# A change to a kernel

A Trainium2 kernel in raw Bass. Each change is traced through the code before it is run; then its result is given, and at the end why.

## The inputs

From the reference program:

~~~python
D_MODEL = 1024
BATCH = 1
SEQ = 1024
DEPTH = 2
DEC_BATCH = 8
DEC_SEQ = 16
PAST_LEN = 256
CHUNK = 64
HGRN_BLOCK = 16
N_AB = (DEPTH + 1) // 2
N_C = DEPTH // 2
H_A = 8
HD_A = 64
W_A = H_A * HD_A
LORA_W = 64
LORA_A = 64
LORA_G = 128
A_COLS = 3 * W_A + LORA_W + LORA_A + LORA_G
A_SPLITS = (W_A, 2 * W_A, 3 * W_A, 3 * W_A + LORA_W, 3 * W_A + LORA_W + LORA_A)
LNX_EPS = 64e-5
H_B = 16
HD_B = 64
W_B = H_B * HD_B
G_B = 2
N_B = 128
CONV_W = 4
XBC = W_B + 2 * G_B * N_B
B_COLS = W_B + XBC + H_B
IN_AB = A_COLS + B_COLS
MIX_AB = W_A + W_B
H_C = 8
DK_C = 128
DV_C = 128
W_C = H_C * DK_C
IN_C = 4 * W_C
D_FF = -(-8 * D_MODEL // (3 * 256)) * 256
kernel_name = 'rwkv7_mamba2_hgrn2_streaming_encoder_step'
~~~

## The kernel

This version passes the check below. Parts that the changes do not touch are left out, as marked.

~~~python
import math
from contextlib import ExitStack, contextmanager
import concourse.bass as bass
from concourse import mybir
F32 = mybir.dt.float32
F32R = mybir.dt.float32r
ACT = mybir.ActivationFunctionType
ALU = mybir.AluOpType
ds = bass.ds
P = 128
D = 1024
KD = D // P
TP = 1024
# ... lines 14 to 16 left out
NT = T // P
NTP = TP // P
# ... lines 19 to 21 left out
BLK = 16
NB = P // BLK
# ... lines 24 to 52 left out
def bc(ap, axis, n):
    ap = ap.unsqueeze(axis)
    shape = list(ap.shape)
    shape[axis] = n
    return ap.to_broadcast(shape)
class Phase:
# ... lines 59 to 66 left out
    def sb(self, name, shape, dt=F32):
        return self.ctx.enter_context(self.nc.sbuf_tensor(f"{self.name}_{name}", shape, dt))
    def ps(self, name, shape):
        return self.ctx.enter_context(self.nc.psum_tensor(f"{self.name}_{name}", shape, F32))
    def sems(self, names):
        new = [self.nc.alloc_semaphore(f"{self.name}_{n}") for n in names.split()]
        self.own_sems += new
        return new
    def block(self):
        return self.ctx.enter_context(self.nc.Block())
def prologue(nc, g, A):
    KS = 2
    PER = KD // KS
    with Phase(nc, "pro") as ph:
        w = ph.sb("w", [P, PER, KS, QW])
        rows = ph.sb("rows", [P, GW])
# ... lines 83 to 146 left out
        def _(pool):
# ... lines 148 to 152 left out
            def keep(view, base, mult, pattern, op=ALU.is_ge, fill=0.0):
                then(nc.gpsimd.affine_select(out=view, in_=view, compare_op=op, fill=fill, base=base,
                                             pattern=pattern, channel_multiplier=mult))
# ... lines 156 to 267 left out
        ins = nc.tensor.matmul(out[32 * u:32 * u + SEQS, :], g.scT[:, k, :], w[:, u * GW:(u + 1) * GW],
                               start=(k == 0), stop=(k == KD - 1))
    return ins
def add_bias(nc, g, quad, turned):
    at = quad * 16
# ... lines 273 to 277 left out
    at = ROW_A["norm_ffn_w" if which else "norm_mix_w"] + layer * KD
# ... lines 279 to 285 left out
        self.rows = ph.sb("ada_rows", [P, GW])
# ... lines 287 to 346 left out
class Norm:
    def __init__(self, nc, g, ph, ring, layer, which, sq, tail=True, room=None):
# ... lines 349 to 373 left out
        def products(u, ks, chunks, before=None):
# ... lines 375 to 421 left out
        for at, n in shifts:
# ... lines 423 to 426 left out
        for at, n in shifts:
# ... lines 428 to 430 left out
    def normed(self, dve, s, u, pieces, rows=P):
# ... lines 432 to 440 left out
    def shift_samples(self, out, u, rows=P):
        return self.nc.vector.tensor_tensor(out, out, bc(self.bias[0:rows, u, 1:SEQS], 2, LS), ALU.add)
    def take(self, dve, s, u, out, rows=P):
# ... lines 444 to 454 left out
        self.raw_in, self.hi_half, self.split, self.mult, self.used = (names[i:i + 2] for i in range(0, 10, 2))
        self.held, self.half_split = names[10], names[11:]
    def load(self, sp, s, u, kt, src, at, cols=P):
        if is_zero(s) and u == 0:
            return
        at = reg(sp, at)
# ... lines 461 to 500 left out
    def multiply(self, pe, s, u, kt, xH, xL, before=None, rows=P, wide=False, by_half=False, ks=None, passed=None):
# ... lines 502 to 513 left out
        ins = self.products(u, kt, ks, range(NCH), xH, xL, parts, rows, wide, passed)
        if ks[-1] == kt - 1:
            ins.then_inc(self.mult[u], 1)
    def products(self, u, kt, ks, chunks, xH, xL, before=None, rows=P, wide=False, passed=None):
# ... lines 518 to 548 left out
def project_gates(nc, g, weights):
    n_steps = NC_ // 2
    with Phase(nc, "in_c") as ph:
        ring = Ring(nc, g, ph, KD)
        acc, mult, used = ring.acc, ring.mult, ring.used
# ... lines 554 to 572 left out
        def _(pool):
# ... lines 574 to 583 left out
            def keep(view, base, mult, pattern):
                then(nc.gpsimd.affine_select(out=view, in_=view, compare_op=ALU.is_ge, fill=0.0, base=base,
                                             pattern=pattern, channel_multiplier=mult))
# ... lines 587 to 653 left out
        def _(dve):
            stt = nc.vector.scalar_tensor_tensor
# ... lines 656 to 678 left out
def project_mixers(nc, g, A):
# ... lines 680 to 682 left out
    with Phase(nc, "in_ab") as ph:
        ring = Ring(nc, g, ph, KD)
        acc, mult, used = ring.acc, ring.mult, ring.used
# ... lines 686 to 791 left out
        def _(dve):
            tt, stt = nc.vector.tensor_tensor, nc.vector.scalar_tensor_tensor
# ... lines 794 to 899 left out
        add = GatedAdd(nc, g, ph, ring, gate, sq[:, :])
# ... lines 901 to 973 left out
class Mixed:
    def __init__(self, nc, g, ph, layer, which, groups, out1, out2, room, room2, tail=True):
# ... lines 976 to 980 left out
        self.S = ph.sb("S", [P, 2, HALF, P])
# ... lines 982 to 1000 left out
        (self.p1_copied, self.u2_copied, self.u3_copied, self.c11_done, self.c12_half, self.c12_done, self.c22_done,
         self.c21_done, self.near1, self.near2, self.far1_out, self.far2_out, self.far1_added, self.far2_added) = ph.sems(
# ... lines 1003 to 1018 left out
        tt, S = self.nc.gpsimd.tensor_tensor, self.S
# ... lines 1020 to 1028 left out
        tt, S = self.nc.gpsimd.tensor_tensor, self.S
# ... lines 1030 to 1034 left out
        copy, at = self.nc.scalar.copy, CH - NS * LS
# ... lines 1036 to 1040 left out
        low, S = self.low, self.S
# ... lines 1042 to 1053 left out
        low, S = self.low, self.S
# ... lines 1055 to 1065 left out
    def product(self, slot, bank, x, start=True, stop=True, n=CH, before=None):
# ... lines 1067 to 1077 left out
    def far(self, slot, bank, half, first, before=None):
# ... lines 1079 to 1095 left out
        mixed(3, BY, B21, before=lambda k: pe.wait_ge(self.b_lo, HALF + k + 1)).then_inc(self.p2_mm, 1)
        pe.wait_ge(self.samples_ready, 1)
        far(2, BFAR1, 0, True, before=lambda k: pe.wait_ge(self.h_lo, k + 1)).then_inc(self.far1a_mm, 1)
        far(3, BFAR1, 1, False, before=lambda k: pe.wait_ge(self.h_lo, HALF + k + 1)).then_inc(self.far1_mm, 1)
# ... lines 1100 to 1105 left out
        mixed(2, BZ, T1, before=lambda k: pe.wait_ge(self.t_lo, k // 2 + 1)).then_inc(self.p5_mm, 1)
# ... lines 1107 to 1112 left out
        mixed(2, BV, B22, before=lambda k: pe.wait_ge(self.b_lo, 2 * HALF + k + 1)).then_inc(self.p3_mm, 1)
        pe.wait_ge(self.c11_done, 1)
        mixed(0, BY, T4, before=lambda k: pe.wait_ge(self.t_lo, 5 + k // 2)).then_inc(self.p4_mm, 1)
# ... lines 1116 to 1150 left out
    def scaled(self, out, src, k, signal):
        self.nc.scalar.activation(out, src, ACT.Copy, scale=self.sc[:, k, 0:1]).then_inc(signal, 1)
# ... lines 1153 to 1169 left out
    def act_first(self, act):
        nc, g, high, S = self.nc, self.g, self.high, self.S
# ... lines 1172 to 1174 left out
        def weigh(n, c):
            for k in range(HALF):
                ins = nc.scalar.activation(self.diffs[n][:, k, :], g.xT[:, k, c * CH:(c + 1) * CH], ACT.Copy,
                                           scale=self.sc[:, k, 0:1])
            ins.then_inc(self.diff_half, 1)
        def log_sum(c):
            act.wait_ge(self.sums_mm, c + 1)
            nc.scalar.activation(self.rstd[:, c * CH:(c + 1) * CH], self.acc[:, BSUM + c % 2, 0:CH], ACT.Ln,
                                 bias=g.eps[:, 0:1], scale=1.0 / D).then_inc(self.ln_done, 1)
# ... lines 1184 to 1224 left out
        nc.scalar.activation(self.rstd[:, :], self.rstd[:, :], ACT.Exp, scale=-0.5).then_inc(self.rstd_done, 1)
# ... lines 1226 to 1234 left out
        high, S = self.high, self.S
# ... lines 1236 to 1271 left out
    def dve_first(self, dve):
        tt, ms, at = self.nc.vector.tensor_tensor, self.ms, CH - NS * LS
        diff, diff2 = self.diffs
        tt(ms.rearrange("p k (s t) -> p k s t", t=LS), self.g.xT[:, :, TP:T].rearrange("p k (s t) -> p k s t", t=LS),
           bc(self.sc[:, :, 1:SEQS], 3, LS), ALU.mult).then_inc(self.ms_step, 1)
# ... lines 1277 to 1309 left out
        v, tt = self.out[0][:, CH:2 * CH], self.nc.vector.tensor_tensor
# ... lines 1311 to 1321 left out
        tt, out = self.nc.vector.tensor_tensor, self.out[1]
# ... lines 1323 to 1329 left out
    def take_far(self, dve, j, n):
        tt, out, bank = self.nc.vector.tensor_tensor, self.out[n], (BFAR1, BFAR2)[n]
        out_done, bias = (self.far1_out, self.far2_out)[n], self.bias[:, n, :]
        dve.wait_ge((self.far1_mm, self.far2_mm)[n], j + 1)
        tt(out[:, 2 * CH:T], self.acc[:, bank, 0:CH], self.rstd[:, 2 * CH:T], ALU.mult)
        self.nc.vector.tensor_copy(bias, self.acc[:, bank, CH:CH + SHIFTS]).then_inc(out_done, 1)
        dve.wait_ge(out_done, j + 1)
        v = out[:, TP:T].rearrange("p (s t) -> p s t", t=LS)
        tt(v, v, bc(bias[:, 1:SEQS], 2, LS), ALU.add).then_inc((self.far1_added, self.far2_added)[n], 1)
def ffn(nc, g, A, layer, following=None):
# ... lines 1340 to 1344 left out
    with Phase(nc, f"ffn{layer}") as ph:
# ... lines 1346 to 1352 left out
        silu_done, multiplied, hidden_done, stored = ph.sems("silu_done multiplied hidden_done stored")
        (u_in0, u_in1, u_hi, u_lo, down_in0, down_in1, down_hi, down_lo, down_mm, down_used, added, squared, sum_done) = ph.sems(
# ... lines 1355 to 1497 left out
        def _(dve):
            tt, stt = nc.vector.tensor_tensor, nc.vector.scalar_tensor_tensor
# ... lines 1500 to 1560 left out
def write_y(nc, g, weight, y_prompt, y_sample):
    with Phase(nc, "out") as ph:
        RING, BANKS = 4, 3
        rows = ph.sb("rows", [P, RING, D])
# ... lines 1565 to 1569 left out
        w_in, sq_done, summed, ln_done, rstd_done, turned, scaled = ph.sems(
            "w_in sq_done summed ln_done rstd_done turned scaled")
        outs = ph.sems("out0 out1 out2 out3")
# ... lines 1573 to 1577 left out
        def _(act):
# ... lines 1579 to 1581 left out
            nc.scalar.activation(rstd[:, :], ss[:, 0:NT], ACT.Ln, bias=g.eps[:, 0:1], scale=1.0 / D).then_inc(ln_done, 1)
            act.wait_ge(ln_done, 1)
            nc.scalar.activation(rstd[:, :], rstd[:, :], ACT.Exp, scale=-0.5).then_inc(rstd_done, 1)
# ... lines 1585 to 1612 left out
        def _(sp):
            sp.dma_start(w_row[:, :], weight.rearrange("(o n) -> o n", o=1).to_broadcast([P, D])).then_inc(w_in, 16)
            for t in range(NT):
                sp.wait_ge(scaled, t + 1)
                sp.dma_start(yp[t] if t < NTP else ys, rows[:, t % RING, :]).then_inc(outs[t % RING], 16)
# ... lines 1618 to 1622 left out
    def at(self, n, k=None):
# ... lines 1624 to 1631 left out
    def wait(self, sem, n=1, k=None):
# ... lines 1633 to 1643 left out
HA, HDA = 8, 64
PAIRS = HA // 2
SUB = 64
def rwkv_tiles(nc, g, A, S, S_samples):
    with Phase(nc, "rwkv") as ph:
# ... lines 1649 to 1671 left out
        dec = ph.sb("dec", [P, 3, PAIRS, NB])
        tanh_in = ph.sb("tanh_in", [HDA, P])
        v_tok, b_tok, k_tok = (ph.sb(n, [P, 2, PAIRS, 2, HDA]) for n in ("v_tok", "b_tok", "k_tok"))
# ... lines 1675 to 1688 left out
        bank = ph.ps("bank", [P, 8, BANK])
        (loaded0, loaded1, weights_in, lora_in, lora_mm, sig_done, a_done,
         gl_done, kk_done, kk2_done, ss_mm, kk_max, kk_ln, kinv_done, kkn_done, c_done, cprev_done, exps_done, am1, am2,
         kmod_done, ba_done, rk1, rk_done, dec_done, ar_done, tilde_done, bonus_mm, bonus_done) = ph.sems(
# ... lines 1693 to 1695 left out
        (masks_done, gram_mm, A_mm, gram_k_mm, gram_out, A_out, gram_k_out, T0_done, S1_mm, S1_out, S2_mm, S2_out,
# ... lines 1697 to 1699 left out
         out_done, states_set, RT_mm, RT_out, e_done, gl_mm, rows_in, rows_mm, states_in) = ph.sems(
# ... lines 1701 to 1706 left out
        LAST = NT - 1
# ... lines 1708 to 1732 left out
        def _(act):
# ... lines 1734 to 1762 left out
            def take_gl(u):
                act.wait_ge(gl_mm, u + 1)
                if u >= 3:
                    act.wait_ge(out_done, u - 2)
# ... lines 1767 to 1778 left out
            def exps(u):
# ... lines 1780 to 1782 left out
                nc.scalar.activation(kk2[:, :, :], kk2[:, :, :], ACT.Exp, scale=-0.5).then_inc(kinv_done, 1)
                act.wait_ge(c_done, u + 1)
                if u:
                    act.wait_ge(dec_done, u)
# ... lines 1787 to 1789 left out
                nc.scalar.activation(sig[:, :, :], sig[:, :, :], ACT.Exp, scale=-KAPPA).then_inc(exps_done, 1)
            def take_o(c):
                act.wait_ge(OS_mm, c + 1)
                if c:
                    act.wait_ge(out_done, c)
# ... lines 1795 to 1799 left out
            def norm(c):
# ... lines 1801 to 1804 left out
                nc.scalar.activation(sq[:, :, :], sq[:, :, :], ACT.Exp, scale=-0.5).then_inc(rs_done, 1)
# ... lines 1806 to 1812 left out
            for t in range(-1, NT + 1):
# ... lines 1814 to 1832 left out
                if c == LAST:
                    act.wait_ge(RT_mm, 1)
                    act.wait_ge(out_done, c)
# ... lines 1836 to 1854 left out
        def _(pool):
# ... lines 1856 to 1893 left out
            def gates(u):
                pool.wait_ge(a_done, u + 1)
                pool.wait_ge(loaded[u % 2], 16 * (u // 2) + 16)
                tt(kmod[:, :, :], a_[:, :, :], bc(col("k_a"), 2, P), ALU.mult).then_inc(am1, 1)
                pool.wait_ge(am1, u + 1)
                tt(kmod[:, :, :], kmod[:, :, :], bc(one_minus_ka[:, :], 2, P), ALU.add).then_inc(am2, 1)
# ... lines 1900 to 1907 left out
                copy(dec[:, u % 3, :, 0:P // blk], ends).then_inc(dec_done, 1)
# ... lines 1909 to 1911 left out
        def _(dve):
            tt, stt = nc.vector.tensor_tensor, nc.vector.scalar_tensor_tensor
            nc.vector.memset(S[:, 0, :, :], 0.0).then_inc(S_done, 1)
            def mask_grams(t, first):
                b = t % 2
                mb, mk = (mask_16, mask_16) if t == LAST else (mask_b, mask_k)
                if first:
                    for q in range(2):
                        dve.wait_ge(gram_mm, t + 1)
                        tt(gram_b[:, b, q, :, :, :].rearrange("p j a c -> p j (a c)"),
                           bank[:, q, :].rearrange("p (j c) -> p j c", c=2 * SUB),
                           bc(mb[:, :, :].rearrange("p a c -> p (a c)"), 1, PAIRS), ALU.mult).then_inc(gram_out, 1)
                        dve.wait_ge(A_mm, t + 1)
                        n = 1 if t == LAST else 3
                        tt(A_low[:, q, 0:n, :, :], bc(four(bank[:, 4 + q, 0:4 * SUB]), 1, n),
                           bc(mask_A[:, 0:n, :], 2, PAIRS), ALU.mult).then_inc(A_out, 1)
                    return
                for q in range(2):
                    dve.wait_ge(gram_k_mm, t + 1)
                    tt(gram_k[:, b, q, :, :, :].rearrange("p j a c -> p j (a c)"),
                       bank[:, 2 + q, :].rearrange("p (j c) -> p j c", c=2 * SUB),
                       bc(mk[:, :, :].rearrange("p a c -> p (a c)"), 1, PAIRS), ALU.mult).then_inc(gram_k_out, 1)
# ... lines 1934 to 1947 left out
            def new_state(c, s):
# ... lines 1949 to 1952 left out
                dve.wait_ge(dec_done, c + 1)
                tt(dst, dst, bc(dec[:, c % 3, :, s], 2, HDA), ALU.mult).then_inc(S_done, 1)
            def keys(u):
                dve.wait_ge(loaded[u % 2], 16 * (u // 2) + 16)
                tt(kk[:, :, :], k_(u), bc(col("k_k"), 2, P), ALU.mult).then_inc(kk_done, 1)
# ... lines 1958 to 1965 left out
            def decay(u):
                dve.wait_ge(ss_mm, u + 1)
# ... lines 1968 to 1989 left out
            def bonus_v(u):
                dve.wait_ge(bonus_mm, u + 1)
                if u >= 3:
                    dve.wait_ge(out_done, u - 2)
                tt(flat(bonus[:, u % 3, :, :]), bank[:, 2, :], flat(v_(u)), ALU.mult).then_inc(bonus_done, 1)
            def add_o(c):
# ... lines 1996 to 1998 left out
                tt(v, v, bank[:, 2:4, 0:4 * SUB].rearrange("p s (j c) -> p s j c", c=SUB), ALU.add).then_inc(o_done, 1)
# ... lines 2000 to 2005 left out
            def finish(c):
                dve.wait_ge(rs_done, c + 1)
                for j in range(PAIRS):
                    ins = stt(o_[:, j, :], o_[:, j, :], col("lnx_w")[:, j:j + 1], sq[:, j, :], ALU.mult, ALU.mult)
                ins.then_inc(normed, 1)
                dve.wait_ge(normed, c + 1)
# ... lines 2012 to 2014 left out
                tt(g.act[:, 0:PAIRS, c * P:(c + 1) * P], o_[:, :, :], gl[:, c % 3, :, :], ALU.mult).then_inc(out_done, 1)
# ... lines 2016 to 2025 left out
            def sample_new_states():
                dve.wait_ge(dec_done, NT)
                for i in range(4):
# ... lines 2029 to 2032 left out
                    tt(v, v, bc(dec[:, LAST % 3, :, 2 * i:2 * i + 2], 3, HDA), ALU.mult).then_inc(S_done, 1)
# ... lines 2034 to 2092 left out
            dve.wait_ge(out_done, NT)
            dve.wait_ge(S_done, 2 * LAST + 5)
        @block.tensor
        def _(pe):
# ... lines 2097 to 2122 left out
            def square_sum(u):
# ... lines 2124 to 2126 left out
                mm(bank[:, 6, :], g.ones64[:, :], flat(kk2[:, :, :]), start=True, stop=True).then_inc(ss_mm, 1)
            def bonus_sum(u):
                pe.wait_ge(rk_done, u + 1)
                pe.wait_ge(sig_done, u + 1)
                if u >= 2:
                    pe.wait_ge(o_done, u - 1)
                mm(bank[:, 2, :], g.ones64[:, :], flat(k_(u)), start=True, stop=True).then_inc(bonus_mm, 1)
            def grams(t):
# ... lines 2135 to 2137 left out
                if t:
                    pe.wait_ge(R_done, 2 * t)
                    pe.wait_ge(T5_done, 2 * t)
                    if t >= 2:
                        pe.wait_ge(o_done, t - 1)
# ... lines 2143 to 2220 left out
            def state_rows(c, s):
                pe.wait_ge(S_done, 2 * c + s + 1)
# ... lines 2223 to 2254 left out
            def outputs(c):
# ... lines 2256 to 2267 left out
                if c < LAST:
                    pe.wait_ge(S_done, 2 * c + 3)
# ... lines 2270 to 2307 left out
            def sample_update(parts):
                c = LAST
                pe.wait_ge(e_done, 2)
                if parts[-1] > 1:
                    pe.wait_ge(o_done, NT)
# ... lines 2313 to 2325 left out
            def mean(c):
                pe.wait_ge(o_done, c + 1)
# ... lines 2328 to 2406 left out
def between(nc, g, A, rw_S, rw_S_samples, early, decays, rwkv_out, shift_out, conv_out):
    with Phase(nc, "between") as ph:
# ... lines 2409 to 2417 left out
        (dt_in, y_done, abs_done, ea, e_done, l_done, dt_done, la_done, dtT, tok_done,
         seq_done, dec_mm, seq_mm, piece, piece_out, rwkv_stored, stored) = ph.sems(
# ... lines 2420 to 2422 left out
        tok, dec, dec_seq = decays.tok, decays.dec, decays.dec_seq
# ... lines 2424 to 2445 left out
        def _(act):
# ... lines 2447 to 2455 left out
            nc.scalar.activation(dt_e, dt_e, ACT.Exp, scale=-1.0).then_inc(e_done, 1)
# ... lines 2457 to 2470 left out
        def _(dve):
            tt, stt = nc.vector.tensor_tensor, nc.vector.scalar_tensor_tensor
# ... lines 2473 to 2475 left out
            stt(dt_e, dt_y, -1.0, dt_y, ALU.mult, ALU.max).then_inc(abs_done, 1)
            dve.wait_ge(l_done, 1)
            stt(dt_raw, dt_y, 0.0, dt_e, ALU.max, ALU.add).then_inc(dt_done, 1)
# ... lines 2479 to 2485 left out
            tt(la_seq[:, :, :], bc(tok[:, 1, NTP, :], 1, NB), bc(g.blockmask[:, :], 2, HB), ALU.mult).then_inc(seq_done, 1)
        @block.tensor
        def _(pe):
# ... lines 2489 to 2524 left out
            mm(pd[:, 0, 0:NB * HB], g.ones[:, :], la_seq[:, :, :].rearrange("p b h -> p (b h)"),
               start=True, stop=True).then_inc(seq_mm, 1)
            pieces(N_RW + 2, PIECES)
class Decays:
    def __init__(self, nc, ctx):
        sb = lambda name, shape: ctx.enter_context(nc.sbuf_tensor(name, shape, F32))
        self.tok = sb("mb_tok", [P, 2, NT, HB])
        self.dec = sb("mb_dec", [P, (2 * NT + NTP) * HB])
        self.dec_seq = sb("mb_dec_seq", [P, NB, HB])
    def of(self, kind, t):
        at = ({"start": 0, "end": NT, "whole": 2 * NT}[kind] + t) * HB
        return self.dec[:, at:at + HB]
def first_mixers_of(nc, g, A, rwkv_out, shift_out, conv_out, ssm_out):
    with ExitStack() as outer:
        keep = lambda name, shape: outer.enter_context(nc.sbuf_tensor(name, shape, F32))
        shared = keep("mixer_shared", [P, (4 + NS) * PAIRS * HDA])
# ... lines 2541 to 2543 left out
        S, S_samples = keep("mb_S", [P, 2, WB]), keep("mb_S_samples", [P, NS, WB])
        decays = Decays(nc, outer)
        xbc = keep("mb_xbc", [P, 2, NXBC, P])
# ... lines 2547 to 2555 left out
def columns_of(g, j0, j1, t):
    at = slice(HALO + t * P, HALO + (t + 1) * P)
    return g.pT[j0 * P:j1 * P, :].rearrange("(j p) c -> p j c", p=P)[:, :, at]
def mamba_tiles(nc, g, A, S, S_samples, decays, shared, xbc, first_x, states_in, ssm_out, following):
    with Phase(nc, "mamba") as ph:
        rows = xbc[:, :, :, :].rearrange("p u j c -> p (u j c)").rearrange("p (r c) -> p r c", c=WB)
# ... lines 2562 to 2572 left out
        bank = ph.ps("bank", [P, 8, BANK])
        (x_in0, x_in1, z_in, mask_set, RL_done, xT, xd_done, CB_mm, CB_done, B_out, seg_mm, seg_out, att_done, xde_done,
         inter_mm, intra_mm, y1_done, y2_done, st_mm, S_scaled, S_done, yT, skip_done, yz_done, sq_done, ss_mm, var_ln,
         rs_done, out_done, Ce_done, xde_split, seq_scaled, seq_T, seq_in, last_T, last_out) = ph.sems(
            "x_in0 x_in1 z_in mask_set RL_done xT xd_done CB_mm CB_done B_out seg_mm seg_out att_done xde_done "
            "inter_mm intra_mm y1_done y2_done st_mm S_scaled S_done yT skip_done yz_done sq_done ss_mm var_ln "
            "rs_done out_done Ce_done xde_split seq_scaled seq_T seq_in last_T last_out")
        stored = ph.sems("out0 out1 out2")
        x_in = (x_in0, x_in1)
        block = ph.block()
        LAST = NT - 1
# ... lines 2584 to 2586 left out
        heads = lambda i: slice(GH * i, GH * i + GH)
# ... lines 2588 to 2591 left out
        def _(sp):
            for u in range(NT):
                if u >= 2:
                    sp.wait_ge(skip_done, u - 1)
                    sp.wait_ge(inter_mm, u - 1)
# ... lines 2597 to 2600 left out
            for i in range(SEQS):
# ... lines 2602 to 2605 left out
                if i == NS - 1:
                    sp.wait_ge(st_mm, NTP + NS)
# ... lines 2608 to 2611 left out
        def _(act):
            nc.scalar.preload_act_table_set("natural_log_exp_and_others")
            def spread_decays(u, half):
# ... lines 2615 to 2617 left out
                for h in range(half * GH, half * GH + GH):
                    ins = nc.scalar.activation(RL[:, h, :], mask[:, :], ACT.Identity, scale=decays.tok[:, 1, u, h:h + 1])
# ... lines 2620 to 2625 left out
            def take_seg(u, i):
# ... lines 2627 to 2629 left out
                nc.scalar.activation(att[:, i * QH:(i + 1) * QH, :].rearrange("p h l -> p (h l)"), bank[:, i % 2, :],
                                     ACT.Exp, scale=-1.0).then_inc(seg_out, 1)
# ... lines 2632 to 2634 left out
            def root(t):
                act.wait_ge(ss_mm, t + 1)
                if t:
                    act.wait_ge(out_done, t)
                nc.scalar.activation(rs[:, :, :].rearrange("p g c -> p (g c)"), bank[:, sums_at(t), 0:256], ACT.Ln,
                                     bias=g.eps[:, 1:2], scale=1.0 / (WB // 2)).then_inc(var_ln, 1)
                act.wait_ge(var_ln, t + 1)
                nc.scalar.activation(rs[:, :, :], rs[:, :, :], ACT.Exp, scale=-0.5).then_inc(rs_done, 1)
# ... lines 2643 to 2693 left out
        def _(dve):
            tt, stt = nc.vector.tensor_tensor, nc.vector.scalar_tensor_tensor
            nc.vector.memset(S[:, 0, :], 0.0).then_inc(S_done, 1)
            def inter(t):
                dve.wait_ge(inter_mm, t + 1)
                if t:
                    dve.wait_ge(yT, t)
                for i in range(2):
                    ins = tt(by_head(y_tok[:, i * BANK:(i + 1) * BANK]), by_head(bank[:, 2 + i, :]),
                             bc(decays.of("start", t)[:, heads(i)], 2, HDB), ALU.mult)
# ... lines 2704 to 2711 left out
            def finish(t):
                dve.wait_ge(rs_done, t + 1)
                for j in range(KB):
                    w = g.colB[:, ROW_B["norm_b_w"] + j:ROW_B["norm_b_w"] + j + 1]
                    ins = stt(g.act[:, PAIRS + j, t * P:(t + 1) * P], y[:, j, :], w, rs[:, j // 4, :], ALU.mult, ALU.mult)
                ins.then_inc(out_done, 1)
            def weigh(u):
# ... lines 2719 to 2722 left out
                for i in range(2):
                    ins = tt(xd[:, heads(i), :], by_head(bank[:, 4 + i, :]), bc(decays.tok[:, 0, u, heads(i)], 2, HDB),
                             ALU.mult)
                ins.then_inc(xd_done, 1)
            def mask_CB(u):
                dve.wait_ge(CB_mm, u + 1)
                if u:
                    dve.wait_ge(att_done, u)
                mask = g.notafter if u == LAST else g.notafter128
                tt(CBm[:, :, :], bank[:, 2, 0:256].rearrange("p (g c) -> p g c", c=P), bc(mask[:, :], 1, 2),
                   ALU.mult).then_inc(CB_done, 1)
            def scale_state(t):
                tt(by_head(S[:, (t + 1) % 2, :]), by_head(S[:, t % 2, :]), bc(decays.of("whole", t), 2, HDB), ALU.mult
                   ).then_inc(S_scaled, 1)
            def add_state(t):
# ... lines 2738 to 2740 left out
                tt(v, v, bank[:, 4:6, :], ALU.add).then_inc(S_done, 1)
            def skip(t):
                dve.wait_ge(yT, t + 1)
                if t:
                    dve.wait_ge(out_done, t)
                for j in range(KB):
                    ins = stt(y[:, j, :], xbc[:, t % 2, j, :], g.dskip[:, j:j + 1],
# ... lines 2748 to 2753 left out
            def to_end(u):
# ... lines 2755 to 2757 left out
                tt(xde[:, :, :], xd[:, :, :], bc(decays.of("end", u), 2, HDB), ALU.mult).then_inc(xde_done, 1)
            def scores(u):
                dve.wait_ge(CB_done, u + 1)
                for i in range(2):
                    dve.wait_ge(seg_out, 4 * u + 2 * i + 2)
                    ins = tt(att[:, heads(i), :], att[:, heads(i), :], bc(CBm[:, i, :], 1, GH), ALU.mult)
                ins.then_inc(att_done, 1)
# ... lines 2765 to 2772 left out
            def scale_sequence(b):
                v = by_head(S_samples[:, b, :])
                tt(v, v, bc(decays.dec_seq[:, b, :], 2, HDB), ALU.mult).then_inc(seq_scaled, 1)
            def add_sequence(b):
                dve.wait_ge(st_mm, NTP + b + 1)
# ... lines 2778 to 2780 left out
                tt(v, v, bank[:, at:at + 2, :], ALU.add).then_inc(S_done, 1)
# ... lines 2782 to 2811 left out
            dve.wait_ge(out_done, NT)
            dve.wait_ge(S_done, NT + NS)
        @block.tensor
        def _(pe):
            mm, turn = nc.tensor.matmul, nc.tensor.transpose
            def inter(t):
# ... lines 2818 to 2821 left out
                if t < LAST:
                    pe.wait_ge(S_done, t + 1)
# ... lines 2824 to 2826 left out
                else:
                    pe.wait_ge(Ce_done, 1)
                    for i in range(2):
                        for e in range(2):
                            for n in range(4):
                                rows = slice(32 * n, 32 * n + 32)
                                ins = mm(bank[rows, 2 + i, :], C_e[:, i, e, rows],
                                         S_samples[:, 2 * n + e, i * BANK:(i + 1) * BANK], start=(e == 0), stop=(e == 1))
                ins.then_inc(inter_mm, 1)
            def intra(t):
                pe.wait_ge(att_done, t + 1)
# ... lines 2838 to 2844 left out
            def turn_x(u):
                pe.wait_ge(*x_ready(u))
                if u >= 2:
                    pe.wait_ge(S_done, u)
# ... lines 2849 to 2891 left out
            def turn_last(i):
                if i == 0:
                    pe.wait_ge(seg_out, 4 * NT)
                    pe.wait_ge(var_ln, LAST)
                    pe.wait_ge(S_done, NTP + 1)
                else:
                    pe.wait_ge(skip_done, NT)
                    pe.wait_ge(last_out, 2 * i)
                    pe.wait_ge(S_done, NTP + 1 + i)
                src = S[:, NTP % 2, :] if i == 0 else S_samples[:, i - 1, :]
# ... lines 2902 to 2905 left out
            def sequence_state(b):
                if b == 0:
                    pe.wait_ge(xde_split, 1)
                elif b == 1:
                    pe.wait_ge(last_out, 2)
                else:
                    pe.wait_ge(S_done, NTP + 1 + b - 1)
                rows_ = slice(32 * (b // 2), 32 * (b // 2) + 32)
# ... lines 2914 to 2917 left out
            def square_sum(t):
# ... lines 2919 to 2927 left out
                ins.then_inc(ss_mm, 1)
# ... lines 2929 to 2960 left out
HC = 8
# ... lines 2962 to 2965 left out
def hgrn(nc, g, A, out_p, out_s, following):
    with Phase(nc, "hgrn") as ph:
# ... lines 2968 to 2975 left out
        k_tok, v_tok = arr("k_tok"), g.raw
        S = arr("S", 2)
# ... lines 2978 to 2982 left out
        dec = small[:, 0:HC * NB].rearrange("p (h b) -> p h b", b=NB)
        near = small[:, HC * NB:HC * NB + HC * STRIP].rearrange("p (h c) -> p h c", c=STRIP)
        near_mask = small[:, HC * NB + HC * STRIP:HC * NB + HC * STRIP + 6 * STRIP].rearrange("p (i c) -> p i c", c=STRIP)
        sums_r, far, mask_e = g.decay_sums, g.far[:, :], g.row_half
        V_e = kqg[:, 1, 0:2 * HC, :].rearrange("p h c -> p (h c)").rearrange("p (h e v) -> p h e v", e=2, v=P)
        more = arr("more")
        S_seq = [late[:, h * NB:(h + 1) * NB, :] for h in range(4)] + [
            S[:, (NTP + 1) % 2], v_tok[:, (NTP + 1) % 2], more[:, :, :], gate[:, (NTP + 1) % 2]]
        bank = ph.ps("bank", [P, 8, BANK])
# ... lines 2992 to 3001 stand in the diff
        block = ph.block()
        LAST = NT - 1
        flat = lambda ap: ap.rearrange("p h c -> p (h c)")
        two = lambda ap, i: ap[:, 4 * i:4 * i + 4, :].rearrange("p h c -> p (h c)")
        pair = lambda b: bank[:, b:b + 2, :].rearrange("p a c -> p (a c)")
        heads = lambda b: bank[:, b:b + 2, :].rearrange("p a (h c) -> p (a h) c", c=P)
        GROUPS = (("rem", "cum", 64), (32, 16, 8), (4, 2, 1))
        LAST_GROUPS = (("rem", "cum", 8), (4, 2, 1))
        def groups_of(t):
            return GROUPS if t < LAST else LAST_GROUPS
        def sums_of(t, j):
# ... lines 3013 to 3018 stand in the diff
        def halves(ap, m):
            v = ap.rearrange("p h (m u c) -> p (h m) u c", u=2, c=m)
            return v[:, :, 0, :], v[:, :, 1, :]
        strips = [slice(i * STRIP, (i + 1) * STRIP) for i in range(P // STRIP)]
        def near_bank(b):
            return bank[:, b, 0:HC * STRIP].rearrange("p (h c) -> p h c", c=STRIP)
        Q_e = Qe, buffer_of(LAST, "rem")
        inter = buffer_of(LAST, "cum")
        @block.sync
        def _(sp):
            src = g.pT[0:5 * HC * P, :].rearrange("(j p) c -> p j c", p=P)
            for u in range(NT):
                cols = slice(u * P + HALO, u * P + HALO + P)
# ... lines 3032 to 3035 left out
                if u >= 2:
                    sp.wait_ge(out_done, u - 1)
# ... lines 3038 to 3040 left out
            def load_states(h):
                sp.dma_start(S_seq[h], A["state_hgrn"][:, 0, h].rearrange("b k v -> k b v")).then_inc(seq_in[h // 2], 16)
            for h in (0, 1, 2, 3, 6):
                load_states(h)
            sp.wait_ge(S_done, HC * NTP + 1)
            sp.dma_start(out_p[0, 0].rearrange("h k v -> k h v"), S[:, NTP % 2, :, :]).then_inc(S_out, 16)
            sp.wait_ge(o_mm, NTP)
            load_states(4)
            load_states(5)
            sp.wait_ge(out_done, NTP)
            load_states(7)
            for h in range(HC):
                if h == HC - 1:
                    sp.wait_ge(o_mm, NT)
                    sp.wait_ge(Ve_done, 1)
                    load_first(g, sp, following)
                sp.wait_ge(seq_new, h + 1)
                sp.dma_start(out_s[:, 0, h].rearrange("b k v -> k b v"), S_seq[h]).then_inc(seq_out, 16)
# ... lines 3059 to 3061 left out
        def _(act):
            copy = nc.scalar.copy
            def decays(t, j, first, last):
                if (t or j == 2) and first == 0:
                    if j == 0:
                        act.wait_ge(gram_mm, 4 * (t - 1) + 1)
                    elif j == 1:
# ... lines 3069 to 3074 left out
                for p2 in range(first, last):
                    act.wait_ge(X_mm, NP * t + PAIRS_ * j + p2 + 1)
                    b = p2 % 2 * 2
                    nc.scalar.activation(out[:, 2 * p2:2 * p2 + 2],
# ... lines 3079 to 3086 left out
            def take_k(t):
                act.wait_ge(kT, t + 1)
                copy(flat(k_tok[:, :, :]), pair(6)).then_inc(k_out, 1)
            def take_o(c):
                act.wait_ge(o_mm, c + 1)
                if c:
                    act.wait_ge(out_done, c)
                copy(flat(o_[:, :, :]), pair(6)).then_inc(o_done, 1)
            def squares(c):
                act.wait_ge(o_done, c + 1)
                nc.scalar.activation(osq[:, :, :], o_[:, :, :], ACT.Square).then_inc(osq_done, 1)
            def norm(c):
                act.wait_ge(ss_mm, c + 1)
# ... lines 3100 to 3105 stand in the diff
                mid, front = 0 <= t <= LAST, u <= LAST
                if 0 <= c:
                    take_o(c)
                if mid:
# ... lines 3110 to 3115 stand in the diff
                if 0 <= c:
                    norm(c)
# ... lines 3118 to 3126 stand in the diff
                    decays(u, 0, 0, PAIRS_)
        @block.gpsimd
        def _(pool):
            pool.wait_ge(v_out, NT)
            pool.wait_ge(KQ_done, 7 * NTP)
            pool.wait_ge(Qe_done, NTP)
            pool.wait_ge(gram0, NTP)
            for h in range(HC):
# ... lines 3135 to 3140 stand in the diff
            nc.vector.memset(S[:, 0, :, :], 0.0).then_inc(S_done, 1)
            def low_part(u):
                dve.wait_ge(lf_out, u + 1)
                tt(flat(lf_tok[:, 1]), pair(0), flat(lf_tok[:, 0]).bitcast(F32), ALU.subtract).then_inc(lf_low, 1)
            def end_keys(t):
                dve.wait_ge(loaded[t % 2], 16 * (t // 2 + 1))
                dve.wait_ge(E_done, NP * t + PAIRS_)
                E_rem, E_cum = buffer_of(t, "rem"), buffer_of(t, "cum")
                tt(E_rem, E_rem, k_[:, t % 2], ALU.mult).then_inc(krem_done, 1)
                if t:
                    dve.wait_ge(S_done, HC * t + 1)
                blk = BLK if t == LAST else P
                nc.vector.tensor_copy(dec[:, :, 0:P // blk],
                                      E_cum.rearrange("p h (b c) -> p h b c", c=blk)[:, :, :, blk - 1]
                                      ).then_inc(dec_done, 1)
            def queries(t):
                if t:
                    dve.wait_ge(o_mm, t)
# ... lines 3159 to 3166 left out
            def level(t, m):
                j = [m in names for names in groups_of(t)].index(True)
# ... lines 3169 to 3172 left out
            def set_near_masks():
                for r in strips:
                    ins = nc.vector.tensor_copy(near_mask[r, 0:5, :], g.level_mask[r, :, r])
                ins.then_inc(near_set, 1)
                dve.wait_ge(near_set, 1)
                tt(near_mask[:, 5, :], near_mask[:, 0, :], near_mask[:, 1, :], ALU.add).then_inc(near_set, 1)
                for i in range(2, 5):
                    dve.wait_ge(near_set, i)
                    tt(near_mask[:, 5, :], near_mask[:, 5, :], near_mask[:, i, :], ALU.add).then_inc(near_set, 1)
            def clear():
                nc.vector.memset(att, 0.0).then_inc(cleared, 1)
            def diagonal(t):
                dve.wait_ge(gram0, t + 1)
                if t:
                    dve.wait_ge(att_done, t)
                else:
                    dve.wait_ge(near_set, 5)
                tt(near, near_bank(4), bc(near_mask[:, 4, :], 1, HC), ALU.mult).then_inc(att0, 1)
            def take(b, mask):
                for i in range(2):
                    ins = nc.vector.copy_predicated(att[:, 4 * i:4 * i + 4, :], bc(mask, 1, 4).bitcast(mybir.dt.uint32),
                                                    bank[:, b + i, :].rearrange("p (h c) -> p h c", c=P))
                return ins
            def far_scores(t):
                dve.wait_ge(gram_far, 3 * t + 3)
                dve.wait_ge(cleared, 1)
                take(4, far).then_inc(att_far, 1)
            def scores(t, i):
                dve.wait_ge(gram_mm, 4 * t + i + 1)
                dve.wait_ge(att_out if i else att0, 4 * t + i if i else t + 1)
                nc.vector.copy_predicated(near, bc(near_mask[:, i, :], 1, HC).bitcast(mybir.dt.uint32),
                                          near_bank(NEAR_BANK[i])).then_inc(att_out, 1)
            def near_scores(t):
# ... lines 3206 to 3208 left out
                else:
                    dve.wait_ge(cleared, 2)
                for r in strips:
                    ins = nc.vector.copy_predicated(att[r, :, r], bc(near_mask[r, 5, :], 1, HC).bitcast(mybir.dt.uint32),
                                                    near[r, :, :])
                ins.then_inc(att_done, 1)
            def new_state(t):
                dve.wait_ge(H_mm, t + 1)
                dve.wait_ge(dec_done, t + 1)
                if t:
                    dve.wait_ge(S_done, HC * t + 1)
                for h in range(HC):
# ... lines 3221 to 3235 stand in the diff
                ins = tt(o_[:, :, :], o_[:, :, :], rs[:, :, :], ALU.mult)
                ins.then_inc(normed, 1)
                dve.wait_ge(normed, c + 1)
                tt(g.act[:, 0:HC, c * P:(c + 1) * P], o_[:, :, :], gate[:, c % 2], ALU.mult).then_inc(out_done, 1)
            set_near_masks()
            nc.vector.memset(bank[:, 4:6, :], 0.0)
            clear()
            for t in range(-1, NT + 1):
# ... lines 3244 to 3260 left out
                if mid:
# ... lines 3262 to 3264 left out
                    else:
                        clear()
                        dve.wait_ge(kT, NT)
                        queries_of(1, Qodd_done)
# ... lines 3269 to 3279 left out
            dve.wait_ge(out_done, NT)
        @block.tensor
        def _(pe):
            mm, turn = nc.tensor.matmul, nc.tensor.transpose
            def exponents(t, j, first=0, last=PAIRS_):
                for p2 in range(first, last):
                    b = p2 % 2 * 2
                    if j == 0 and p2 == 0:
                        pe.wait_ge(lf_low, t + 1)
                    elif j == 0 and p2 == 1:
                        pe.wait_ge(v_out, t + 1)
                    else:
                        pe.wait_ge(E_done, NP * t + PAIRS_ * j + p2 - 1)
                    at = sums_of(t, j)
                    for h in (2 * p2, 2 * p2 + 1):
# ... lines 3295 to 3298 left out
            def gram0_of(t):
                pe.wait_ge(loaded[t % 2], 16 * (t // 2 + 1))
                if t == 0:
                    pe.wait_ge(cleared, 1)
# ... lines 3303 to 3306 left out
            def far_of(t, n):
                m = LEVELS[n]
                pe.wait_ge(KQ_done, 7 * t + n + 1)
                if n == 0:
                    pe.wait_ge(att0, t + 1)
                    if t:
                        pe.wait_ge(var1, t)
# ... lines 3314 to 3320 left out
            def gram_of(t, i):
                KQ = buffer_of(t, FINE[i])
                pe.wait_ge(KQ_done, 7 * t + (3 if t < LAST else 0) + i + 1)
                if i == 0:
                    if t < LAST:
                        pe.wait_ge(S_done, HC * (t + 1) + 1)
                    else:
                        pe.wait_ge(k_out, t + 1)
                elif i == 1:
                    pe.wait_ge(att_far if t < LAST else att0, t + 1)
                    if t == LAST:
                        pe.wait_ge(var1, t)
# ... lines 3333 to 3336 left out
            def keys(t):
                E_rem = buffer_of(t, "rem")
                pe.wait_ge(krem_done, t + 1)
                if t:
                    pe.wait_ge(o_done, t)
                for h in range(HC):
                    ins = turn(bank[:, 6 + h // 4, h % 4 * P:(h % 4 + 1) * P], E_rem[:, h, :], g.ident[:, :])
                ins.then_inc(kT, 1)
            def chunk_states(t):
                pe.wait_ge(k_out, t + 1)
                for h in range(HC):
                    ins = mm(bank[:, 6 + h // 4, h % 4 * P:(h % 4 + 1) * P], k_tok[:, h, :], v_tok[:, t % 2, h, :],
                             start=True, stop=True)
                ins.then_inc(H_mm, 1)
# ... lines 3351 to 3366 stand in the diff
                for h in range(HC):
                    out = bank[:, 6 + h // 4, h % 4 * P:(h % 4 + 1) * P]
                    mm(out, v_tok[:, t % 2, h, :], att[:, h, :], start=True, stop=False)
                    if t < LAST:
                        ins = mm(out, S[:, t % 2, h, :], Qe[:, h, :], start=False, stop=True)
                    else:
                        ins = mm(out, inter[:, h, :], g.ident[:, :], start=False, stop=True)
                ins.then_inc(o_mm, 1)
            def from_sequences():
                pe.wait_ge(E_done, NP * LAST + 2 * PAIRS_)
                pe.wait_ge(Qe_done, NT)
                pe.wait_ge(Qodd_done, 1)
                for h in range(HC):
                    pe.wait_ge(seq_in[h // 2], 32)
                    for e in range(2):
                        for i in range(4):
# ... lines 3383 to 3389 stand in the diff
                for i in range(2):
                    ins = mm(bank[:, 4 + i, :], g.ones[:, :], two(osq, i), start=True, stop=True)
                ins.then_inc(ss_mm, 1)
            def turn_gate(u):
                pe.wait_ge(late_in, 16 * u + 16)
                if u:
                    pe.wait_ge(E_done, NP * u)
                for h in range(HC):
# ... lines 3398 to 3444 left out
def allocate(nc, g, ctx):
    def sb(name, shape):
        return ctx.enter_context(nc.sbuf_tensor(name, shape, F32))
# ... lines 3448 to 3454 left out
    g.blockmask = sb("blockmask", [P, NB])
# ... lines 3456 to 3460 left out
    g.scale = sb("scale", [P, DEPTH, 2, KD, SEQS])
    g.modcol = lambda layer, j: g.mod[:, (layer * 6 + j) * KD:(layer * 6 + j + 1) * KD, :]
def allocate_first_mixers(nc, g, ctx):
    def sb(name, shape):
        return ctx.enter_context(nc.sbuf_tensor(name, shape, F32))
    g.reset = sb("reset", [P, 4 * P])
    g.ones64 = sb("ones64", [P, P])
    g.before = sb("before", [P, P])
    g.notafter = sb("notafter", [P, P])
    g.after = sb("after", [P, P])
# ... lines 3471 to 3507 left out
def decay_sums(nc, g):
    with nc.sbuf_tensor("decay_sums", [P, 12, P], F32R) as g.decay_sums, \
            nc.sbuf_tensor("far", [P, P], F32) as g.far, nc.sbuf_tensor("row_half", [P, 2], F32) as g.row_half:
        yield
@contextmanager
def mixer_output(nc, g):
    with nc.sbuf_tensor(f"act{nc.next_id()}", [P, KACT, T], F32) as g.act:
        yield
@contextmanager
def normed_x(nc, g):
    with nc.sbuf_tensor(f"hH{nc.next_id()}", [P, KD, T + SHIFTS + 2], F32R) as g.hH, \
            nc.sbuf_tensor(f"hL{nc.next_id()}", [P, KD, T + SHIFTS + 2], F32R) as g.hL:
# ... lines 3520 to 3539 left out
~~~

## The check

Each version is built for the chip and then run in the instruction-level simulator with its race detector on. The run must end, and the outputs must be finite and agree with the reference within bounds. A version can fail by a data race, a semaphore race, a deadlock, NaN or inf, wrong values, a read of memory that it has not written, or a refusal by the build. The simulator fills memory that was never written with NaN and refuses most reads of bytes that still belong to an earlier tile. The race detector takes semaphore waits and drains, with what follows from them, as order. Queue order serves between TensorE's matmuls and transposes, except in the row-tile case below; on another engine it does not order a compute instruction's write after an earlier compute instruction's read, whatever the distance. It also counts as data races, when nothing orders them, two engines on one PSUM bank and 32-partition quadrant, reads included; two matmuls from different row tiles of one tiling mode into one bank and quadrant; and two Pool instructions in which different Q7 cores both read or both write the same 16 partitions, the cores being counted from each operand's start partition. A wait on an engine's compute instruction covers its earlier compute instructions. Most reads of SBUF or PSUM bytes last written under another tensor's name are refused, padding included.

## Change 1, to the kernel above

~~~diff
--- before.py
+++ after.py
@@ -2992,10 +2992,10 @@
         (loaded0, loaded1, late_in, lf_low, lfT, lf_out, vT, v_out, X_mm, E_done,
          krem_done, dec_done, Qe_done, KQ_done, kT, k_out, gram0, gram_far, gram_mm, att0, att_far, att_out,
          H_mm, S_done, o_mm, o_done, osq_done, ss_mm, var1, rs_done, normed, out_done, Ve_done, seq_new,
-         Qodd_done, inter_mm, inter_out, near_set, att_done, cleared) = ph.sems(
+         Qodd_done, inter_mm, inter_out, near_set, att_done, cleared, kept_p, kept_a) = ph.sems(
             "loaded0 loaded1 late_in lf_low lfT lf_out vT v_out X_mm E_done "
             "krem_done dec_done Qe_done KQ_done kT k_out gram0 gram_far gram_mm att0 att_far att_out "
-            "H_mm S_done o_mm o_done osq_done ss_mm var1 rs_done normed out_done Ve_done seq_new Qodd_done inter_mm inter_out near_set att_done cleared")
+            "H_mm S_done o_mm o_done osq_done ss_mm var1 rs_done normed out_done Ve_done seq_new Qodd_done inter_mm inter_out near_set att_done cleared kept_p kept_a")
         loaded = (loaded0, loaded1)
         seq_in0, seq_in1, seq_in2, seq_in3, seq_out, S_out = ph.sems("seq_in0 seq_in1 seq_in2 seq_in3 seq_out S_out")
         seq_in = (seq_in0, seq_in1, seq_in2, seq_in3)
@@ -3013,6 +3013,7 @@
             return 3 * j if t < LAST else (9, 6)[j]
         PAIRS_ = HC // 2
         NP = len(GROUPS) * PAIRS_
+        KEPT_P, KEPT_A = (0, 2, 4, 6, 7), (1, 3, 5)
         def buffer_of(t, name):
             j, i = [(j, names.index(name)) for j, names in enumerate(groups_of(t)) if name in names][0]
             return E[:, (len(GROUPS) * t + j) % 2, i, :, :]
@@ -3100,6 +3101,13 @@
                 nc.scalar.activation(flat(rs[:, :, :]), pair(4), ACT.Ln, bias=g.eps[:, 1:2], scale=1.0 / P).then_inc(var1, 1)
                 act.wait_ge(var1, c + 1)
                 nc.scalar.activation(rs[:, :, :], rs[:, :, :], ACT.Exp, scale=-0.5).then_inc(rs_done, 1)
+            def keep(h):
+                act.wait_ge(inter_mm, h + 1)
+                act.wait_ge(dec_done, NT)
+                for b in range(NB):
+                    v = S_seq[h][:, b, :]
+                    ins = nc.scalar.activation(v, v, ACT.Copy, scale=dec[:, h, b:b + 1])
+                ins.then_inc(kept_a, 1)
             nc.scalar.preload_act_table_set("natural_log_exp_and_others")
             for t in range(-1, NT + 1):
                 c, u = t - 1, t + 1
@@ -3110,6 +3118,8 @@
                     decays(t, 1, 0, 2)
                 if 0 <= c:
                     squares(c)
+                if c == LAST:
+                    keep(KEPT_A[2])
                 if mid:
                     decays(t, 1, 2, PAIRS_)
                     take_k(t)
@@ -3118,9 +3128,11 @@
                 if mid and t < LAST:
                     decays(t, 2, 0, PAIRS_)
                 if t == LAST:
-                    act.wait_ge(inter_mm, 1)
+                    act.wait_ge(inter_mm, HC)
                     act.wait_ge(dec_done, NT)
                     copy(flat(inter), pair(0)).then_inc(inter_out, 1)
+                    keep(KEPT_A[0])
+                    keep(KEPT_A[1])
                 if front:
                     take_lf(u)
                     take_v(u)
@@ -3135,6 +3147,10 @@
                 ins = nc.gpsimd.tensor_tensor(V_e[:, h], bc(v_tok[:, LAST % 2, h, :], 1, 2), bc(mask_e[:, :], 2, P),
                                               ALU.mult)
             ins.then_inc(Ve_done, 1)
+            pool.wait_ge(dec_done, NT)
+            for h in KEPT_P:
+                pool.wait_ge(inter_mm, h + 1)
+                nc.gpsimd.tensor_tensor(S_seq[h], S_seq[h], bc(dec[:, h, :], 2, P), ALU.mult).then_inc(kept_p, 1)
         @block.vector
         def _(dve):
             tt, stt = nc.vector.tensor_tensor, nc.vector.scalar_tensor_tensor
@@ -3221,15 +3237,15 @@
                     stt(S[:, (t + 1) % 2, h, :], S[:, t % 2, h, :], dec[:, h, 0:1],
                         bank[:, 6 + h // 4, h % 4 * P:(h % 4 + 1) * P], ALU.mult, ALU.add).then_inc(S_done, 1)
             def new_sequences():
-                dve.wait_ge(dec_done, NT)
-                for p2 in range(HC // 2):
-                    dve.wait_ge(H_mm, NTP + p2 + 1)
-                    for h in (2 * p2, 2 * p2 + 1):
-                        for b in range(NB):
-                            at = (h % 2) * 2 * P + (b % 2) * P
-                            v = S_seq[h][:, b, :]
-                            ins = stt(v, v, dec[:, h, b:b + 1], bank[:, b // 2, at:at + P], ALU.mult, ALU.add)
-                        ins.then_inc(seq_new, 1)
+                for h in range(HC):
+                    dve.wait_ge(H_mm, NTP + h + 1)
+                    if h in KEPT_P:
+                        dve.wait_ge(kept_p, KEPT_P.index(h) + 1)
+                    else:
+                        dve.wait_ge(kept_a, KEPT_A.index(h) + 1)
+                    at = (h % 2) * 2 * P
+                    v = S_seq[h].rearrange("p (i e) v -> p i (e v)", e=2)
+                    tt(v, v, bank[:, 0:4, at:at + 2 * P], ALU.add).then_inc(seq_new, 1)
             def finish(c):
                 dve.wait_ge(rs_done, c + 1)
                 dve.wait_ge(osq_done, c + 1)
@@ -3351,16 +3367,16 @@
             def sequence_states(p2):
                 pe.wait_ge(Ve_done, 1)
                 pe.wait_ge(k_out, NT)
-                if p2:
-                    pe.wait_ge(seq_new, 2 * p2)
-                else:
+                if p2 == 0:
                     pe.wait_ge(inter_out, 1)
-                for i in range(4):
-                    rows = slice(32 * i, 32 * i + 32)
-                    for h in (2 * p2, 2 * p2 + 1):
+                for h in (2 * p2, 2 * p2 + 1):
+                    if p2:
+                        pe.wait_ge(seq_new, h - 1)
+                    for i in range(4):
+                        rows = slice(32 * i, 32 * i + 32)
                         ins = mm(bank[:, i, (h % 2) * 2 * P:(h % 2 + 1) * 2 * P], k_tok[rows, h, :],
                                  V_e[rows, h, :, :].rearrange("p e v -> p (e v)"), start=True, stop=True)
-                ins.then_inc(H_mm, 1)
+                    ins.then_inc(H_mm, 1)
             def outputs(t):
                 pe.wait_ge(att_done, t + 1)
                 pe.wait_ge(Qe_done, t + 1)
@@ -3383,7 +3399,7 @@
                             rows = slice(32 * i, 32 * i + 32)
                             ins = mm(bank[rows, h // 4, h % 4 * P:(h % 4 + 1) * P], Q_e[e][:, h, rows],
                                      S_seq[h][:, 2 * i + e, :], start=(e == 0), stop=(e == 1))
-                ins.then_inc(inter_mm, 1)
+                    ins.then_inc(inter_mm, 1)
             def square_sum(c):
                 pe.wait_ge(osq_done, c + 1)
                 pe.wait_ge(att0 if c < LAST else att_out, c + 2 if c < LAST else 4 * NT)
~~~

### Trace

1. The hunks in order.
- Semaphores: `kept_p` and `kept_a` are added to the tuple and to the name string.
- Constants: `KEPT_P = (0, 2, 4, 6, 7)` and `KEPT_A = (1, 3, 5)`.
- ScalarE: `keep(h)` scales `S_seq[h]` in place by `dec[:, h, b]` over 8 blocks and increments `kept_a`.
- ScalarE loop: `keep(5)` is called at `c == LAST`. The wait `inter_mm >= 1` becomes `inter_mm >= HC`, followed by `keep(1)` and `keep(3)` after the copy to `inter`.
- Pool: after `V_e`, it multiplies the five `KEPT_P` heads in place by `dec` and increments `kept_p`.
- VectorE: `new_sequences` becomes one add per head over banks 0 to 3, waiting on `H_mm` per head.
- TensorE `sequence_states`: head is now the outer loop, with a wait `seq_new >= h - 1` for `p2 > 0` and `H_mm` incremented per head.
- TensorE `from_sequences`: `inter_mm` is incremented per head.

2. Names and counts. Both the tuple and the string gain two names at the end, in the same order. T/P gives NT with NTP = 1024/128 = 8, and the code's `S[:, NTP % 2]` and `LAST = NT - 1` fit NT = 9 and LAST = 8. `chunk_states` increments `H_mm` once per prompt tile, and `new_state(t)` waits for `t + 1`, so the base is NTP = 8. Per-head increments then take it to 9..16, and the DVE waits `NTP + h + 1` = 9..16. The counts agree.

3. `inter_mm`. It was one increment after all heads and is now one per head, total 8. The ScalarE copy now waits for `HC` = 8, so it still follows every `from_sequences` matmul. `pool.wait_ge(inter_mm, h + 1)` and `keep`'s wait for `h + 1` mean that heads 0..h have been read by TensorE. The in-place scaling therefore cannot precede the matmuls that need the old state. That closes the write-after-read on `S_seq[h]`.

4. Who writes `S_seq[h]` first? The DMA in `load_states(h)`, which increments `seq_in[h // 2]`. TensorE waits `pe.wait_ge(seq_in[h // 2], 32)` before its matmuls for h, and 32 is the total of the pair's two DMAs. Through `inter_mm`, Pool and ScalarE inherit that landing. `dec` is written by VectorE in `end_keys(LAST)`, and both new users wait `dec_done` at NT. Closed.

5. Aliases. `S_seq[5]` is `v_tok[:, 1]`, while `V_e` reads `v_tok[:, LAST % 2]` = `v_tok[:, 0]`. `S_seq[4]` is `S[:, 1]`, while the stored prompt state is `S[:, 0]`. Neither is touched by the new scaling of the other. Closed.

6. Shapes and legality. `dec[:, h, :]` is [128, 8], broadcast on axis 2 to [128, 8, 128], which matches `S_seq[h]`. The Pool op is SBUF only, as the Trainium skill's PSUM page requires of GpSimd. ScalarE takes a [P, 1] pointer scale. The VectorE add has one SBUF and one PSUM input: `S_seq[h]` as [128, 4, 256] and `bank[:, 0:4, at:at + 256]` as [128, 4, 256]. Block b = 2i + e sits in bank i at column offset e*128, the same as the old `b // 2` and `b % 2`. The arithmetic is old*dec + sum. All of it is legal, and the values are right if the order holds.

7. Pool neighbours. The `V_e` ops and the five new multiplies start at partition 0 across 128 partitions, so each Q7 core handles its own 16. The new multiplies do not read `V_e`. Closed.

8. Does the rearranged wait structure deadlock? ScalarE at t = 8 needs `inter_mm` = 8. That needs `load_states(7)`, which follows `out_done >= NTP` = 8, as it did when the single increment came after head 7. `keep(1)` and `keep(3)` then need only `inter_mm` and `dec_done`. `inter_out` is raised before them, so TensorE's first pair does not wait on them. `keep(5)` at t = 9 needs `inter_mm` >= 6, already reached, and comes after `squares`. The DVE takes heads 0 to 7, and `kept_a` reaches 1, 2, 3 for heads 1, 3, 5; `kept_p` reaches 1..5 for heads 0, 2, 4, 6, 7. `KEPT_P.index` and `KEPT_A.index` give these values. No cycle shows in the printed lines; the call sites of `new_sequences` and `sequence_states` are left out.

9. `sequence_states`, row tiles. For each head, `rows` 32i..32i+31 goes to bank i. Bank i therefore always receives row tile i, whatever the loop order, and two row tiles never share a bank. Closed.

10. Can VectorE be reading a bank while TensorE writes another head into it? Each head writes all four banks 0 to 3, in columns 0..255 for even h and 256..511 for odd h. Output partitions are all 128. The DVE add for each head reads all four banks. So consecutive heads use disjoint columns of the same bank and quadrants. The Trainium skill's PSUM page says that disjoint columns of one bank × quadrant still collide between two engines and that guarding must be by bank × quadrant, not by address.

11. First trip, p2 = 0. TensorE waits `Ve_done`, `k_out`, `inter_out`, issues four matmuls for head 0, and increments `H_mm` to 9. For h = 1 `if p2:` is false, so nothing is waited on, and four matmuls into banks 0 to 3 follow. VectorE may pass `H_mm >= 9` and `kept_p >= 1` and read banks 0 to 3 for head 0 while head 1 is written. An unseen wait ahead of `new_sequences` on the VectorE queue might happen to cover head 1 here, so this trip alone is not decisive.

12. Middle trip, p2 = 1, h = 2. TensorE waits `seq_new >= 1`, so only head 0's add is finished. It then writes head 2 into banks 0 to 3, columns 0..255. VectorE's next instruction is head 1's add, after `H_mm >= 10` and `kept_a >= 1`, reading banks 0 to 3, columns 256..511. Could either wait place the add after head 2's matmuls? `H_mm` = 10 marks head 1's matmuls only, and `kept_a` = 1 comes from ScalarE's `keep(1)`, which depends on `inter_mm` and `dec_done`. Could `seq_new >= 1` place head 2's matmuls after head 1's add? That add raises `seq_new` to 2, not 1. No order exists in either direction, and the lines between are all printed inside the two functions.

13. Later trips repeat it. h = 3 waits `seq_new >= 2` while head 2's add is open; h = 7 waits `seq_new >= 6`, with head 6's add still open. The removed form waited `seq_new >= 2 * p2` before a pair and raised `H_mm` only after both heads, so writes and reads of a pair alternated. The new double-buffering by column half breaks that alternation.

14. Remaining place: the output DMA of `S_seq[h]` waits `seq_new >= h + 1`, which is the new add's own increment and covers the earlier scaling through `kept_p` or `kept_a`. Closed.

15. Weighing. Data, counts and operands hold, and no deadlock was found. The column halves are disjoint in bytes but share banks 0 to 3 and all quadrants, so the TensorE writes of head h and the VectorE read of head h - 1 are unordered accesses to one bank. From head 2 on this follows from the printed waits whatever the call sites are. The forecast is a data race, reported as a PSUM bank conflict between `sequence_states` and `new_sequences`.

Verdict before the run: it fails with a data race (chance of passing: 4 in 100).

### Result

The version failed with a data race.

~~~text
PsumBankConflict: PSUM bank conflict (core 0): DVE READ(hgrn_bank) and the earlier PE WRITE(hgrn_bank) both use PSUM bank 0, partitions 0-31, and nothing orders them: the earlier instruction is PE instruction #17954 and engine DVE is only synchronized with PE instructions through #17953.
Prior Instruction I-27243 :  PE Matmult out=[dt.float32@hgrn_bank_set+256:[[4096, 128], [1, 256]]] in=[dt.float32@hgrn_kqg_set+3328:[[6144, 32], [1, 256]], dt.float32@hgrn_k_tok_set+128:[[1024, 32], [1, 128]]] start_tensor_calc=True stop_tensor_calc=True tile_size=(32, 128) tile_position=(0, 0) 
Current Instruction I-24121 : DVE TensorTensor wait:S[hgrn_kept_p]>=1 out=[dt.float32@hgrn_late_set:[[4096, 128], [1, 1024]]] in=[dt.float32@hgrn_late_set:[[4096, 128], [1, 1024]], dt.float32@hgrn_bank_set:[[4096, 128], [512, 4], [1, 256]]] op=AluOpType.add  update:S[hgrn_seq_new]++1
~~~

## Trying a fix

Steps 10 and 11 found it: DVE's head-0 add (kept_p>=1) is synchronized only through PE #17953; #17954 is head 1's matmul into bank 0 at offset 256. Steps 12 and 13 repeat it. Writes and reads must alternate by pair, which adds no early PE wait.

~~~diff
--- before.py
+++ after.py
@@ -3239,5 +3239,5 @@
             def new_sequences():
                 for h in range(HC):
-                    dve.wait_ge(H_mm, NTP + h + 1)
+                    dve.wait_ge(H_mm, NTP + h // 2 * 2 + 2)
                     if h in KEPT_P:
                         dve.wait_ge(kept_p, KEPT_P.index(h) + 1)
@@ -3372,5 +3372,5 @@
                 for h in (2 * p2, 2 * p2 + 1):
                     if p2:
-                        pe.wait_ge(seq_new, h - 1)
+                        pe.wait_ge(seq_new, 2 * p2)
                     for i in range(4):
                         rows = slice(32 * i, 32 * i + 32)
~~~

Both adds of a pair now wait for H_mm 10, 12, 14 or 16, so no matmul of the pair is open; the next pair waits for seq_new 2, 4 or 6, so both adds are finished. Head 1's matmuls wait for nothing new, as before the change. The remaining risk is a fault hidden by the first, such as head 5's add waiting on keep(5) in a left-out call order. That risk looks small. Chance of passing: 88 in 100.

The patched version passed the check.

The run confirms that alternating by pair passes, on no chip. The patch cures the fault and keeps the split scaling, the single add per head and the per-head increments. It gives up the overlap of each head's add with the next head's matmuls, inside a pair and between pairs. "Writes and reads must alternate by pair" is too strong: alternating by head, with `seq_new` at `h`, orders them too. That form was not run, and whether its wait before head 1's matmuls is met rests on left-out call sites. The deadlock risk was a guess at left-out calls; none came.

## Why change 1 failed

The check's text decides it: two engines on one PSUM bank and 32-partition quadrant need an order, reads included. Before the change `H_mm` rose once per pair and the next pair waited `seq_new` at `2 * p2`, which kept the two apart.

A chip would be harmed when the two overlap: the Trainium skill's PSUM page reports `PSUM_COLLISION` and wrong read data even at disjoint columns. Not run on a chip.

The trace in hindsight. The forecast was right. Step 10 decided it. Step 11 traced exactly the reported pair but left it "not decisive" because an unseen wait might cover head 1; the message, with VectorE synchronised only through #17953, settles that doubt. Step 12's pair, head 2's matmuls against head 1's add, and step 13's later pairs were not reached in the failing version, since the run stopped at the first conflict.

Step 8's deadlock reading rested partly on left-out call sites. The patched version waits for at least as much at each place and ran to the end, which supports it. Step 2 inferred NT = 9 from its uses, as T is not printed.

Steps 12 and 15 claim too much for head 2: its matmuls come in a second call of `sequence_states`, and a left-out wait between the calls is not excluded. The same holds for the other even heads. For the odd heads of step 13, whose matmuls follow within one call, "whatever the call sites are" holds.

To carry over. When a PSUM hand-off is split from per pair to per head, check for each signal that no later matmul into the same bank and quadrant can run beside the read, even at other columns.
